# A change to a kernel

A Trainium2 kernel in Tile. Each change is traced through the code before it is run; then its result is given, and at the end why.

## The inputs

From the reference program:

~~~python
D_MODEL = 1024
BATCH = 1
SEQ = 1024
DEPTH = 1
CHUNK = 64
HEAD_DIM = 64
N_HEADS_A = 8
N_HEADS_B = 8
WIDTH_A = N_HEADS_A * HEAD_DIM
WIDTH_B = N_HEADS_B * HEAD_DIM
LEFT_CHUNKS = 8
BAND = (LEFT_CHUNKS + 1) * CHUNK
REL_CLIP = 256
N_REL = 2 * REL_CLIP + 1
SB_BLOCK = 128
D_FF = -(-8 * D_MODEL // (3 * 256)) * 256
IN_COLS = 3 * WIDTH_A + 3 * WIDTH_B + 2 * D_MODEL
DEEPNORM_ALPHA = (2 * DEPTH) ** 0.25
DEEPNORM_BETA = (8 * DEPTH) ** -0.25
LN_EPS = 1e-5
kernel_name = "hybrid_chunk_relbias_stickbreaking_deepnorm"
_drawn_inputs = setup_inputs
def setup_inputs(seed: int = 0) -> dict:
    key = jax.random.key(seed)
    ks = jax.random.split(key, 16)
    D = D_MODEL
    x = jax.random.normal(ks[0], (BATCH, SEQ, D), jnp.float32)
    w_in = jax.random.normal(ks[1], (DEPTH, D, IN_COLS), jnp.float32) * D ** -0.5
    col_scale = jnp.concatenate([
        jnp.ones((2 * WIDTH_A,)), jnp.full((WIDTH_A,), DEEPNORM_BETA),
        jnp.ones((2 * WIDTH_B,)), jnp.full((WIDTH_B,), DEEPNORM_BETA),
        jnp.ones((2 * D,))]).astype(jnp.float32)
    w_in = w_in * col_scale
    b_gate = 0.01 * jax.random.normal(ks[2], (DEPTH, 2 * D), jnp.float32)
    rel_bias = 0.1 * jax.random.normal(ks[3], (DEPTH, N_HEADS_A, N_REL), jnp.float32)
    w_proj_a = jax.random.normal(ks[4], (DEPTH, WIDTH_A, D), jnp.float32) * WIDTH_A ** -0.5
    w_proj_b = jax.random.normal(ks[5], (DEPTH, WIDTH_B, D), jnp.float32) * WIDTH_B ** -0.5
    w_out = jax.random.normal(ks[6], (DEPTH, D, D), jnp.float32) * (D ** -0.5 * DEEPNORM_BETA)
    ln1_g = 1.0 + 0.02 * jax.random.normal(ks[7], (DEPTH, D), jnp.float32)
    ln1_b = 0.02 * jax.random.normal(ks[8], (DEPTH, D), jnp.float32)
    w_ffn_in = jax.random.normal(ks[9], (DEPTH, D, 2 * D_FF), jnp.float32) * D ** -0.5
    w_ffn_out = jax.random.normal(ks[10], (DEPTH, D_FF, D), jnp.float32) * (D_FF ** -0.5 * DEEPNORM_BETA)
    ln2_g = 1.0 + 0.02 * jax.random.normal(ks[11], (DEPTH, D), jnp.float32)
    ln2_b = 0.02 * jax.random.normal(ks[12], (DEPTH, D), jnp.float32)
    return {"x": x, "w_in": w_in, "b_gate": b_gate, "rel_bias": rel_bias,
            "w_proj_a": w_proj_a, "w_proj_b": w_proj_b, "w_out": w_out,
            "ln1_g": ln1_g, "ln1_b": ln1_b, "w_ffn_in": w_ffn_in,
            "w_ffn_out": w_ffn_out, "ln2_g": ln2_g, "ln2_b": ln2_b}
def setup_inputs(seed=0):
    import zlib
    import numpy as np
    out = dict(_drawn_inputs(seed))
    spreads = {}
    factors = {'b_gate': 64.0,
     'rel_bias': 8.0,
     'w_proj_a': 3.309,
     'ln1_g': 2.749,
     'ln1_b': 2.86,
     'ln2_g': 7.991,
     'ln2_b': 8.159}
    for name, (base, spread) in spreads.items():
        noise = np.random.default_rng([zlib.crc32(name.encode()), seed]).standard_normal(out[name].shape)
        drawn = base * np.exp(spread * noise) if base else spread * noise
        out[name] = __import__('jax').numpy.asarray(drawn.astype(out[name].dtype))
    for name, factor in factors.items():
        out[name] = (out[name] * factor).astype(out[name].dtype)
    return out
~~~

## The kernel

This version passes the check below. Parts that the changes do not touch are left out, as marked.

~~~python
from contextlib import ExitStack
import numpy as np
import concourse.bacc as _bacc
import concourse.bass as bass
import concourse.tile as tile
from concourse import bass_utils, mybir
from concourse.masks import make_identity
from concourse._compat import with_exitstack
F32 = mybir.dt.float32
F32R = mybir.dt.float32r
AF = mybir.ActivationFunctionType
ALU = mybir.AluOpType
PSUM = bass.MemoryType.PSUM
DRAM = bass.MemoryType.DRAM
P = 128
S = 1024
D = 1024
KT = D // P
DH = 64
N_PAIR = 4
N_REL = 513
D_FF = 2816
NF = D_FF // P
ALPHA = 2.0 ** 0.25
EPS = 1e-5
BIG = 1e30
HW = 512
LO, HI = slice(0, HW), slice(HW, 2 * HW)
LAG = 2
LEAD = ((6, 8, 9, 9, 10, 10, 11, 11, 12, 12, 13, 13), (7, 8, 9, 9, 10, 10, 11, 11, 12, 12, 13, 14))
FILL = (18, 18, 18, 18, 18, 18, 18, 34, 40, 40, 39, 39, 40, 38, 38, 38)
AHEAD = 8
SLOTS = dict(bw=9, pt=4, yt=3, qs=2, kh=2, kl=2, v=2, gt=3, kp=4, op=8, xt=16)
BANKS = dict(mm=2, sc=2, tr=3, pv=1)
@with_exitstack
def hybrid_trunk_kernel(ctx: ExitStack, tc, x, xt, w_first, w_v, w_in, b_gate, rel_bias, w_proj,
                        w_out, ln1_g, ln1_b, w_ffn_in, w_ffn_out, ln2_g, ln2_b, out):
    nc = tc.nc
    cst = ctx.enter_context(tc.tile_pool(name="cst", bufs=1))
    sml = ctx.enter_context(tc.tile_pool(name="sml", bufs=4))
    ps = ctx.enter_context(tc.tile_pool(name="ps", bufs=1, space=PSUM))
    dr = ctx.enter_context(tc.tile_pool(name="dr", bufs=1, space=DRAM))
    pool = ctx.enter_context(tc.tile_pool(name="slots", bufs=1))
    def slot(tag, name, dtype=F32):
        return pool.tile([P, 1024], dtype, tag=tag, name=name, bufs=SLOTS[tag])
    turn_of = {}
    def cycle(tags, name, dtype=F32):
        turn_of[tags] = turn_of.get(tags, -1) + 1
        return slot(tags[turn_of[tags] % len(tags)], name, dtype)
    QKV = ("qs", "kh", "kl", "v")
    def bank(tag, name):
        return ps.tile([P, HW], F32, tag=tag, name=name, bufs=BANKS[tag])
    def dram(name, n):
        return [dr.tile([P, 1024], F32, name=f"{name}{i}") for i in range(n)]
    mm = nc.tensor.matmul
    tr = nc.tensor.transpose
    dma = nc.sync.dma_start
    ident = cst.tile([P, P], F32, name="ident")
    make_identity(nc, ident)
    neghalf = cst.tile([P, 1], F32, name="neghalf")
    nc.gpsimd.memset(neghalf, -0.5)
    bg = cst.tile([P, 16], F32, name="bg")
    q_dr = [dr.tile([2 * P, S], F32, name=f"q_dr{i}") for i in range(8)]
    k_dr = [dr.tile([2 * P, S], F32, name=f"k_dr{i}") for i in range(8)]
    v_dr = [dr.tile([P, 8192], F32, name=f"v_dr{i}") for i in range(2)]
# ... lines 66 to 68 left out
    x1_dr = dram("x1_dr", 8)
    h_dr = dram("h_dr", NF)
    SEVEN = [(f0, f0 + 2) for f0 in (2, 6, 10, 14)]
    ORDER = (1, 2, 6, 5, 7, 3, 4)
    s_dr = [[dram(f"s_dr{g}_{hf}_", 7) for hf in range(2)] for g in range(4)]
    rel_dr = dr.tile([8, 896], F32, name="rel_dr")
    def split(dst_h, dst_l, src):
        return (nc.scalar.copy(dst_h, src),
                nc.vector.tensor_tensor(dst_l, src, dst_h.bitcast(F32), ALU.subtract))
    def mm3(acc, pairs):
        n = len(pairs)
        i = 0
        for lh, ll, rh, rl in pairs:
            mm(acc, lh, rh, start=(i == 0), stop=False)
            mm(acc, lh, rl, start=False, stop=False)
            i += 1
            mm(acc, ll, rh, start=False, stop=(i == n))
    def prep_left(W, nm, src, tag="op", raw="gt"):
        L = W["L"] = slot(raw, f"wL{nm}")
        dma(L, src)
        W["hl"] = split_w(L, f"wl{nm}", tag)
    def split_w(raw, nm, tag):
        h = slot(tag, f"{nm}h", F32R)
        l = slot(tag, f"{nm}l", F32R)
        split(h, l, raw)
        return h, l
    def prep_right(W, nm, src, tag, tag_a=None):
        W["R"] = slot("gt", f"wR{nm}")
        dma(W["R"], src)
        right_sums_b(W, nm, tag)
        right_sums_a(W, nm, tag_a or tag)
    def right_sums_b(W, nm, tag):
        sub = ALU.subtract
        L, R = W["L"], W["R"]
        ta = slot("kp", f"ta{nm}")
        tb = slot("kp", f"tb{nm}")
        nc.vector.tensor_tensor(ta[:, LO], R[:, LO], L[:, LO], sub)
        nc.vector.tensor_tensor(tb[:, LO], R[:, HI], ta[:, LO], sub)
        nc.vector.tensor_tensor(tb[:, HI], L[:, HI], tb[:, LO], sub)
        W["hb"] = split_w(tb, f"wb{nm}", tag)
        W["ta"] = ta
    def right_sums_a(W, nm, tag):
        R, ta = W["R"], W["ta"]
        nc.vector.tensor_tensor(ta[:, HI], R[:, HI], R[:, LO], ALU.subtract)
        W["ha"] = split_w(ta, f"wa{nm}", tag)
    def prep_last(W, nm, tag):
        c = slot(tag, f"wc{nm}", F32R)
        split(c[:, LO], c[:, HI], W["R"][:, HI])
        W["c"] = c
    def product(acc, W, ops, p, first):
        if p == 3:
            wh, wl = W["c"][:, LO], W["c"][:, HI]
# ... lines 121 to 124 left out
        for kt in range(4):
# ... lines 126 to 130 left out
    added = []
    def pair_steps(nm, W, ops, c, done, xtag="mm"):
        st = {}
        def begin(key, tag, p):
            st[key] = bank(tag, f"{key}{nm}")
            product(st[key], W, ops, p, True)
        def add(dst, src):
            added[:] = [nc.vector.tensor_tensor(dst, src, dst, ALU.add)]
        def p1():
            begin("sx", xtag, 1)
            nc.scalar.copy(c("11"), st["sx"])
        def p2():
            begin("sy", "sc", 2)
            add(c("11"), st["sy"])
            done("11", None)
        def p6():
            product(st["sx"], W, ops, 6, False)
            nc.scalar.copy(c("12"), st["sx"])
        def p5():
            begin("sz", "sc", 5)
            nc.scalar.copy(c("22"), st["sz"])
        def p7():
            product(st["sx"], W, ops, 7, False)
            add(c("22"), st["sx"])
            done("22", None)
        def p3():
            product(st["sz"], W, ops, 3, False)
            add(c("12"), st["sz"])
            done("12", None)
        def p4():
            product(st["sx"], W, ops, 4, False)
            done("21", st["sx"])
# ... lines 163 to 167 left out
    V_AT = 5
    work.insert(V_AT, ("v",))
    N_GATE, N_SQUASHED = 5, 4
    work += [("g", j, 24 + j, 32 + j) for j in range(N_GATE)]
    Wa = [dict() for _ in work]
    def left(i):
        prep_left(Wa[i], f"p{i}", w_in[work[i][2]])
    def right(i):
        prep_right(Wa[i], f"p{i}", w_in[work[i][3]], "op")
        prep_last(Wa[i], f"p{i}", "kp")
    sops = {}
    s_tags = iter(["bw"] * 9 + ["pt"] * 4 + ["yt"] * 3)
    for kt in range(4):
# ... lines 181 to 186 left out
    def x_part(k, cs):
        return xraw[k][:, cs]
    warm = cst.tile([P, 256], F32, name="warm")
    nc.vector.memset(warm, 0.0)
    warm_ps = bank("mm", "warm")
    for _ in range(4):
# ... lines 193 to 199 left out
    def x_in(ks, cs):
        for k in ks:
            dma(xraw[k][:, cs], xt[int(cs == HI), k])
    def split_x(k, cs):
        return split(xh[k][:, cs], xl[k][:, cs], x_part(k, cs))
    def in_order(instructions):
        for ins in instructions:
            tc.keep_in_program_order(ins)
# ... lines 208 to 212 left out
        cs = (LO, HI)[j % 2]
# ... lines 214 to 219 left out
    def s_sums(kt):
        a_lo, a_hi, b_lo, b_hi = (x_part(k, cs) for k in (kt, kt + 4) for cs in (LO, HI))
        s24 = slot("kp", f"s24_{kt}")
        put = nc.vector.tensor_tensor
        put(b_hi, a_hi, b_hi, ALU.add)
        put(s24[:, LO], b_hi, a_lo, ALU.subtract)
        put(s24[:, HI], b_lo, s24[:, LO], ALU.subtract)
        put(b_lo, a_lo, a_hi, ALU.subtract)
        split(*sops["s24", kt], s24)
    def s13_split(kt, cs, src):
        split(*(t[:, cs] for t in sops["s13", kt]), x_part(kt + 4, src))
    def s_op(nm, half):
        return [tuple(t[:, half] for t in sops[nm, kt]) for kt in range(4)]
# ... lines 233 to 236 left out
    def small_inputs():
        rel_sb = cycle(QKV, "rel_sb")[0:8, 0:896]
        rel_in = cycle(QKV, "rel_in")[0:8, 0:N_REL]
        dma(rel_in, rel_bias)
        nc.vector.tensor_copy(rel_sb[:, 383:896], rel_in[:, ::-1])
        nc.vector.tensor_copy(rel_sb[:, 0:383], rel_in[:, 512:513].to_broadcast([8, 383]))
        dma(rel_dr, rel_sb)
        dma(bg, b_gate)
    def store_hl(d, hi, lo):
        for h in range(2):
            rows = slice(h * DH, (h + 1) * DH)
            dma(d[h * P:h * P + DH], hi[rows].bitcast(F32))
            dma(d[h * P + DH:(h + 1) * P], lo[rows])
    def project_plain(i):
        pair = work[i][1]
        accs = {(side, half.start): bank("pv" if side and half == HI else "tr",
                                         f"plain{side}_{half.start}")
                for half in (LO, HI) for side in range(2)}
        def part(side, half, k, first, last):
            o = (k // 2 % 2) * HW + side * 2 * P + (k % 2) * P
            wh, wl = (t[:, o:o + P] for t in w0hl[k // 4])
            for n, (lw, rx) in enumerate(((wh, xh), (wh, xl), (wl, xh))):
                mm(accs[side, half.start], lw, rx[k][:, half], start=(first and n == 0),
                   stop=(last and n == 2))
# ... lines 261 to 263 left out
        for side in range(2):
            for k in order_k:
                part(side, HI, k, k == 0, k == KT - 1)
        def take():
            for side, (scale, d) in enumerate(((-0.125, q_dr), (1.0, k_dr))):
                h = cycle(("qs", "kl"), f"hi{side}_{i}", F32R)
                t = cycle(("qs", "kl"), f"lo{side}_{i}")
                for half in (LO, HI):
                    acc = accs[side, half.start]
                    nc.scalar.activation(h[:, half], acc, AF.Copy, scale=scale)
                    nc.vector.scalar_tensor_tensor(t[:, half], acc, scale,
                                                   h[:, half].bitcast(F32),
                                                   ALU.mult, ALU.subtract)
                store_hl(d[pair], h, t)
# ... lines 278 to 281 left out
        def tile_of(side):
            if side not in tl:
                tl[side] = cycle(("qs", "kl") if i < 3 and side == "1" else QKV, f"c{side}_{i}")
            return tl[side]
        def c(name):
            return tile_of(name[1])[:, (LO, HI)[int(name[0]) - 1]]
        def out_qk(side):
            scale = (-0.125 if pair < 4 else 0.125) if side == "1" else 1.0
            t = tl[side]
            h = cycle(QKV, f"hi{side}_{i}", F32R)
            nc.scalar.activation(h, t, AF.Copy, scale=scale)
            nc.vector.scalar_tensor_tensor(t, t, scale, h.bitcast(F32), ALU.mult, ALU.subtract)
            d = (q_dr, k_dr)[side == "2"]
            store_hl(d[pair], h, t)
        def out_g(side):
            col = (int(side) - 1) * 8 + pair
            if pair < N_SQUASHED:
                nc.scalar.activation(tl[side], tl[side], AF.Sigmoid, bias=bg[:, col:col + 1])
            dma(g_dr[2 * pair + int(side) - 1], tl[side])
        out = dict(qk=out_qk, g=out_g)[kind]
        def done(name, acc):
            if name == "21":
                nc.scalar.copy(c("21"), acc)
                out("1")
            elif name == "12":
                out("2")
# ... lines 308 to 310 left out
    def v_load():
        for n, (blk, tags) in enumerate(((0, ("gt", "gt")), (3, ("gt", "kp")), (2, ("kp", "kp")))):
            for h, tag in enumerate(tags):
                v_src[n][h] = slot(tag, f"wv{blk}_{h}")
        again = [slot("kp", "wv1_60"), cycle(QKV, "wv1_61")]
        for n, blk in ((0, 0), (2, 2), (1, 3)):
            for h in range(2):
                dma(v_src[n][h], w_v[blk, h])
        for h in range(2):
            dma(again[h], w_v[1, h])
        v_src.append(again)
    def v_prepare(p):
        put, sub = nc.vector.tensor_tensor, ALU.subtract
        v_ops[p] = []
        for h in range(2):
            X, U, Z, Y = (v_src[n][h] for n in range(4))
# ... lines 327 to 339 left out
    def v_steps():
        bx, by, tiles = [None] * 4, [None] * 4, {}
        def spread(ap):
            return ap.rearrange("p (n c) -> p n c", n=8)
        def tile_of(name, j):
            if (name, j) not in tiles:
                tiles[name, j] = cycle(QKV, f"vc{name}_{j}")
            o = spread(tiles[name, j])
            return o[:, :, 0:DH].bitcast(F32R), o[:, :, DH:P]
        def done(name, j, src):
            hi, lo = tile_of(name, j)
            split(hi, lo, src)
            br, t = int(name in ("12", "22")), j + 4 * int(name[0] == "2")
            dma(v_dr[br][:, t * 1024:(t + 1) * 1024], tiles[name, j])
        def step(p, following):
            accs = by if p in (2, 5, 3) else bx
            first = p in (1, 2, 5)
            def run():
                if following:
                    v_prepare(following)
                if first:
                    for j in range(4):
                        tag = ("mm", "mm", "sc", "sc")[j] if accs is by else ("tr", "tr", "tr", "pv")[j]
                        accs[j] = bank(tag, f"v{p}_{j}")
                for h in range(2):
                    for j in range(4):
                        for i in range(2):
                            kt = 2 * h + i
                            xh_, xl_ = (x[:, j * P:(j + 1) * P] for x in ops_x[p][kt])
                            wh, wl = (w[:, (LO, HI)[i]] for w in v_ops[p][h])
                            for n, (a, b) in enumerate(((xh_, wh), (xh_, wl), (xl_, wh))):
                                mm(accs[j], a, b, start=(first and kt == n == 0),
                                   stop=(kt == 3 and n == 2), skip_group_check=True)
                for j in range(4):
                    acc = spread(accs[j])
                    if p == 4:
                        done("21", j, acc)
                        continue
                    name = {1: "11", 2: "11", 6: "12", 3: "12", 5: "22", 7: "22"}[p]
                    raw = tile_of(name, j)[1]
                    if p in (1, 6, 5):
                        nc.scalar.copy(raw, acc)
                    else:
                        nc.vector.tensor_tensor(raw, acc, raw, ALU.add)
                        done(name, j, raw)
            return run
        order = (1, 2, 6, 5, 7, 3, 4)
        return [step(p, q) for p, q in zip(order, order[1:] + (None,))]
    def aside_work(i):
        if i == 2:
            small_inputs()
        if i >= len(work) - 9:
            store_proj(i - len(work) + 9)
    def run_pairs(steps, left, right, also=lambda i: None, first=2, aside=lambda i: None,
                  then=lambda: None, wide=None, then_right=None):
        n = len(steps)
        for j in range(first):
            steps[j][0]()
            steps[j][1]()
        then()
        for i in range(n):
            rest = steps[i][2:] if i < first else steps[i]
            for j, p in enumerate(rest):
                p()
                if i == wide:
                    if j == 5:
                        left(i + 1)
                    if j == 6:
                        right(i + 1)
                        left(i + 2)
                    continue
                if j == 0 and i + 1 < n and i + 1 != then_right:
                    right(i + 1)
                if j == 2 and i + 2 == then_right:
                    right(i + 2)
                if j == 1 and i + 2 < n and wide not in (i + 1, i + 2):
                    left(i + 2)
                aside(i)
            also(i)
    def begin_w(srcs, name, raw, hl, lo_eng):
        r = raw(f"wr_{name}")
        srcs = srcs if isinstance(srcs, list) else [(slice(0, 1024), srcs)]
        for cs, src in srcs:
            dma(r[:, cs], src)
        def end(tied=False):
            hi = hl(f"wh_{name}", F32R)
            lo = hl(f"wl_{name}", F32R)
            for ins in (nc.scalar.copy(hi, r),
                        lo_eng.tensor_tensor(lo, r, hi.bitcast(F32), ALU.subtract)):
                if tied:
                    tc.keep_in_program_order(ins)
            return hi, lo
        return end
    def load_w(*args):
        return begin_w(*args)()
    wp_dr = [dram(f"wp_dr{i}_", 2) for i in range(8)]
    def store_proj(i):
        br, cc = divmod(i, 4)
        take = lambda name, dtype=F32: cycle(QKV, name, dtype)
        srcs = [(cs, w_proj[2 * cc + j][:, br * HW:(br + 1) * HW])
                for j, cs in enumerate((LO, HI))]
        for d, t in zip(wp_dr[i], load_w(srcs, f"proj{i}", take, take, nc.vector)):
            dma(d, t.bitcast(F32))
    def of(tag):
        return lambda name, dtype=F32: slot(tag, name, dtype)
    def begin_gate(i, lo_eng):
        return begin_w(w_in[24 + (i % 2) * 8 + i // 2], f"g{i}", of("op"), of("op"), lo_eng)
    def gate(i, w, half_way, freed=None):
        gt = slot("gt", f"gate{i}")
        acc = [bank("mm", f"gps{i}_{hf}") for hf in range(1 if freed is None else 2)]
        def part(hf, k):
            ks = slice(k * P, (k + 1) * P)
            for j, (lw, rx) in enumerate(((w[0], xh), (w[0], xl), (w[1], xh))):
                mm(acc[hf], lw[:, ks], rx[k][:, (LO, HI)[hf]], start=(k == j == 0),
                   stop=(k == KT - 1 and j == 2))
                yield 1.0
        def take(hf):
            nc.scalar.copy(gt[:, (LO, HI)[hf]], acc[hf])
        if freed is None:
            for hf in range(2):
                if hf:
                    acc.append(bank("mm", f"gps{i}_1"))
                    half_way()
                for k in range(KT):
                    yield from part(hf, k)
                take(hf)
        else:
            half_way()
# ... lines 468 to 479 left out
    def left_again(i):
        Wa[i]["L"] = slot("gt", f"wLp{i}")
        dma(Wa[i]["L"], w_in[work[i][2]])
    take = project_plain(0)
# ... lines 484 to 493 left out
    def rest_of_start():
        right_sums_a(Wa[1], "p1", "op")
        for kt in range(4):
            s13_split(kt, LO, HI)
        for kt in range(4):
            s13_split(kt, HI, LO)
        prep_last(Wa[1], "p1", "kp")
    def right_or_v(i):
        if i + 1 == V_AT:
            v_load()
            v_prepare(1)
        else:
            right(i + 1)
# ... lines 507 to 524 left out
    def load_v(hd):
        n = 2 * hd["i"] + hd["h"]
        t = slot("v", f"v{n}", F32R)
        hd["v"] = t.rearrange("p (t c) -> p t c", t=8)
        src = v_dr[n // 8].rearrange("p (t n c) -> p n t c", t=8, n=8)
        dma(hd["v"].bitcast(F32), src[:, n % 8])
    def scores(name, hd, b, c0, n):
        q = hd["qs"][:, b * P:(b + 1) * P]
        ksl = slice(b * P + c0, b * P + c0 + n)
        sc = bank("sc", name)
        mm(sc[:, 0:n], q, hd["kh"][:, ksl], start=True, stop=False)
        mm(sc[:, 0:n], q, hd["kl"][:, ksl], start=False, stop=True)
        return sc
    def weight_tiles(nm, g):
        if g == 0:
            return [slot("bw", f"w_{nm}_{i}") for i in range(4)]
        t = [slot("bw", f"w_{nm}_{i}") for i in range(2)]
        return [t[0][:, 0:512], t[0][:, 512:896], t[1][:, 0:256], t[1][:, 256:384]]
    def rel_bias_tile(hd):
# ... lines 544 to 546 left out
        dma(braw[:, 0:640],
            bass.AP(tensor=src.tensor, offset=src.offset, ap=[[1, P], [1, 640]]))
        def end(tied=True):
            bias = hd["bias"] = slot("kp", f"bias{head}")
            ins = nc.scalar.activation(bias[:, 0:640], braw[:, 0:640][:, ::-1], AF.Copy, scale=-1.0)
            if tied:
                tc.keep_in_program_order(ins)
            eng = nc.vector if tied else nc.gpsimd
            eng.memset(bias[0:DH, 576:640], BIG)
            eng.memset(bias[DH:P, 0:DH], BIG)
        return end
    undivided = []
    def flush_soft():
        while undivided:
            undivided.pop()()
    def soft_block(hd, b, s):
# ... lines 563 to 565 left out
        st = sml.tile([P, 4], F32, name=f"st_{nm}", tag="st", bufs=8)
# ... lines 567 to 577 left out
        def divide():
            nc.vector.reciprocal(st[:, 3:4], st[:, 2:3])
            nc.gpsimd.tensor_scalar(s[:, 0:w], s[:, 0:w], st[:, 3:4], 0.0, ALU.mult, ALU.add)
        undivided.append(divide)
    aside = []
    def ident_ps():
        if not aside:
            aside.append(bank("tr", "ident_ps"))
            nc.vector.memset(aside[0], 0.0)
            nc.vector.tensor_copy(aside[0][:, 0:P], ident)
        return aside[0]
# ... lines 589 to 610 left out
    def value_steps(hd, g, wt):
        br, h = hd["br"], hd["h"]
        reach = (4, 8)[br]
        q0 = 4 * g
# ... lines 615 to 618 left out
        for i, kb in enumerate(kbs):
# ... lines 620 to 623 left out
            def turn(kb=kb, lo_q=lo_q, hi_q=hi_q, n=n, pts=pts):
                tp = bank("tr", f"tp_{nm}_{kb}")
                for qb in range(lo_q, hi_q + 1):
                    tr(tp[:, (qb - lo_q) * P:(qb - lo_q + 1) * P],
                       wt[qb - q0][:, (kb - qb) * P:(kb - qb + 1) * P], ident)
                pt = slot("pt", f"pt_{nm}_{kb}", F32R)
                split(pt[:, 0:n], pt[:, HW:HW + n], tp[:, 0:n])
                pts.append(pt)
            def mult(i=i, kb=kb, lo_q=lo_q, n=n, pts=pts):
                v = hd["v"]
                if i == 0:
# ... lines 635 to 640 left out
                if last:
# ... lines 642 to 651 left out
                    else:
# ... lines 653 to 657 left out
                        dma(other[r, gs], both[(DH, 0)[h]:(P, DH)[h], gs])
                        def add():
                            nc.gpsimd.tensor_tensor(yt[r, gs], yt[r, gs], yv[r, gs], ALU.add)
                            if h == 1 and g == 1:
                                if hd["i"] > 4:
                                    for n, cs in ((6, LO), (8, HI)):
                                        later.append([n, lambda cs=cs: split_y(hd["i"], yt, cs)])
                                else:
                                    dma(y_dr[hd["i"]], yt)
# ... lines 667 to 679 left out
        def freed(k):
            if k < 4:
                ends[k] = begin_y(k)
            if 1 < k < 6:
                ends[k - 2](LO)
                pieces.append(lambda: ends[k - 2](HI))
            elif k > 5:
                pieces.pop(0)()
# ... lines 688 to 722 left out
    def begin_proj(br, cc):
        hl = [slot("op", f"wy{p}{br}_{cc}", F32R) for p in "hl"]
        for d, t in zip(wp_dr[4 * br + cc], hl):
            dma(t.bitcast(F32), d)
        return lambda: hl
    def begin_gA(c):
        t = slot("gt", f"gA{c}")
        dma(t, g_dr[2 * c])
        return t
    KEEP, kept = 5, {}
    yh, yl = [None] * 8, [None] * 8
    def begin_y(i):
        raw = slot("op", f"yraw{i}")
        dma(raw, y_dr[i])
        return lambda cs: split_y(i, raw, cs)
    def split_y(i, raw, cs):
        if yh[i] is None:
            yh[i] = slot("xt", f"yh{i}", F32R)
            yl[i] = slot("xt", f"yl{i}", F32R)
        hi, lo = yh[i][:, cs], yl[i][:, cs]
        tc.keep_in_program_order(nc.scalar.copy(hi, raw[:, cs]))
        tc.keep_in_program_order(
            nc.gpsimd.tensor_tensor(lo, raw[:, cs], hi.bitcast(F32), ALU.subtract))
    def squash(t, c, br):
        col = br * 8 + c
        if c >= N_SQUASHED:
            tc.keep_in_program_order(
                nc.scalar.activation(t, t, AF.Sigmoid, bias=bg[:, col:col + 1]))
    fill = fill_all()
    state = dict(t=0.0, done=False)
    def fill_until(t):
        while state["t"] < t and not state["done"]:
            try:
                state["t"] += next(fill)
            except StopIteration:
                state["done"] = True
# ... lines 759 to 761 left out
        def yt_of(i=i, ytile=ytile):
            if not ytile:
                ytile.append(slot("yt", f"yt{i}"))
            return ytile[0]
# ... lines 766 to 772 left out
                def unit(hd=hd, g=g, j=j, box=box):
                    if j == 0:
                        box.extend(weight_tiles(f"{'ab'[hd['br']]}{hd['n']}_{g}", g))
                    (soft_block, stick_block)[hd["br"]](hd, 4 * g + j, box[j])
# ... lines 777 to 788 left out
    for si, (hd, g, st, box) in enumerate(vsteps):
# ... lines 790 to 799 left out
        early = hd["br"] == 0 and st == LAG - 1 and len(pend) == LAG
        if early and g == 1:
            pend.pop(0)()
        while wi < min(hidx * 8 + LEAD[hd["br"]][pos], len(wunits)):
            wunits[wi]()
            wi += 1
        if si == 0:
            goal += AHEAD
            heads[1]["end_bias"](False)
            fill_until(goal)
        if st == 0:
            steps_of[(hidx, g)] = value_steps(hd, g, box)
        turn, mult = steps_of[(hidx, g)][st]
        for item in list(later):
            item[0] -= 1
            if item[0] == 0:
                later.remove(item)
                item[1]()
        turn()
        last = goal
        goal += FILL[hidx] / nhead
        fill_until(0.5 * (last + goal))
        if early and g == 0:
            pend.pop(0)()
        pend.append(mult)
        wait = hd["br"] == 0 and st == LAG
        while len(pend) > LAG + wait:
            pend.pop(0)()
        fill_until(goal)
    for m_ in pend:
        m_()
    fill_until(1e9)
    mh, ml = [], []
    for c in range(8):
        m_slot = of("bw") if c < 4 else lambda name, dtype: cycle(QKV, name, dtype)
        mh.append(m_slot(f"mh{c}", F32R))
        ml.append(m_slot(f"ml{c}", F32R))
    acc_t = [slot(tag, f"acc{tt}") for tt, tag in enumerate(["pt"] * 4 + ["yt"] * 3 + ["bw"])]
    wo_ends, wo = [], []
    for n, c in enumerate((6, 7, 5, 4, 0, 1, 2, 3)):
        if n % 2 == 0:
            w = next_w
            if n < 6:
                next_w = begin_proj(1, (2, 0, 1)[n // 2])()
        gB = slot("kp", f"gB{c}")
        dma(gB, g_dr[2 * c + 1])
        squash(gB, c, 1)
        if c in kept:
            mA = kept[c]
        else:
            mA = slot("op", f"mA{c}")
            dma(mA, m_dr[c])
        for hf, cs in enumerate((LO, HI)):
            acc = bank("sc", f"yBps{c}_{hf}")
            mm3(acc, [(w[0][:, ks], w[1][:, ks], yh[4 + k][:, cs], yl[4 + k][:, cs])
                      for k, ks in ((k, slice((c % 2) * HW + k * P, (c % 2) * HW + (k + 1) * P))
                                    for k in range(4))])
            nc.vector.tensor_tensor(gB[:, cs], acc, gB[:, cs], ALU.mult)
            nc.vector.tensor_tensor(mA[:, cs], gB[:, cs], mA[:, cs], ALU.add)
            split(mh[c][:, cs], ml[c][:, cs], mA[:, cs])
        if wo_ends:
            wo.append(wo_ends.pop()(True))
        if 2 < n < 7:
            wo_ends.append(begin_w(w_out[(n - 3) * P:(n - 2) * P, :], f"o0_{n - 3}", of("gt"),
                                   of("xt"), nc.vector))
    def bcast(src, t):
        dma(t, bass.AP(tensor=src.tensor, offset=src.offset, ap=[[0, P], [1, D]]))
        return t
    def layer_norm(t, g, b, name, quick, done=lambda cs: None, n_st=2):
        st = sml.tile([P, 24], F32, name=f"bn_{name}", tag="bn")
        mv = sml.tile([P, 3], F32, name=f"mv_{name}", tag="mv")
        w = D // n_st
        for j in range(n_st):
            nc.vector.bn_stats(st[:, 6 * j:6 * j + 6], t[:, j * w:(j + 1) * w])
        nc.vector.bn_aggr(mv[:, 0:2], st[:, 0:6 * n_st])
        nc.vector.tensor_scalar(mv[:, 2:3], mv[:, 1:2], EPS, None, ALU.add)
        nc.gpsimd.tensor_tensor(mv[:, 2:3], mv[:, 2:3], neghalf, ALU.pow)
        nc.vector.scalar_tensor_tensor(t, t, mv[:, 0:1], g, ALU.subtract, ALU.mult)
        if quick:
            for cs in (LO, HI):
                nc.vector.scalar_tensor_tensor(t[:, cs], t[:, cs], mv[:, 2:3], b[:, cs],
                                               ALU.mult, ALU.add)
                done(cs)
        else:
            nc.scalar.activation(t, t, AF.Copy, scale=mv[:, 2:3])
            nc.gpsimd.tensor_tensor(t, t, b, ALU.add)
            done(slice(0, D))
    ops_1 = {p: [] for p in range(1, 8)}
    x1raw, x1low, ops_21 = [], [], []
    def x1_operands(hf, acc_t):
        for kt in range(4):
            tps = []
            for k in (kt, kt + 4):
                tp = bank("tr", f"x1ps{hf}_{k}")
                for j in range(4):
                    ins = tr(tp[:, j * P:(j + 1) * P],
                             acc_t[4 * hf + j][:, k * P:(k + 1) * P], ident)
                    if j == k == 0:
                        tc.keep_in_program_order(ins)
                tps.append(tp)
            if hf == 0:
                raw = slot("op", f"x1raw{kt}")
                for i in range(2):
                    o = slot("xt", f"x1A1{i}_{kt}", F32R)
                    split(o[:, LO], o[:, HI], tps[i])
                    nc.scalar.copy(raw[:, (LO, HI)[i]], tps[i])
                    ops_1[1 + i].append((o[:, LO], o[:, HI]))
                x1raw.append(raw)
            else:
                low = slot("kp", f"x1low{kt}")
                for i, (o, to) in enumerate(((cycle(QKV, f"x1A21_{kt}", F32R), ops_21),
                                             (slot("pt", f"x1A22_{kt}", F32R), ops_1[4]))):
                    split(o[:, LO], o[:, HI], tps[i])
                    nc.scalar.copy(low[:, (LO, HI)[i]], tps[i])
                    to.append((o[:, LO], o[:, HI]))
                x1low.append(low)
        if hf == 0:
            return
        put, sub = nc.vector.tensor_tensor, ALU.subtract
        def split_two(src, pa, pb, tags, kt):
            h = cycle(tags, f"x1S{pa}{pb}h_{kt}", F32R)
            l = cycle(tags, f"x1S{pa}{pb}l_{kt}", F32R)
            split(h, l, src)
            ops_1[pa].append((h[:, LO], l[:, LO]))
            ops_1[pb].append((h[:, HI], l[:, HI]))
        for kt in range(4):
            raw, low = x1raw[kt], x1low[kt]
            put(low[:, HI], low[:, LO], low[:, HI], ALU.add)
            put(low[:, LO], raw[:, LO], low[:, LO], sub)
            put(raw[:, LO], low[:, HI], raw[:, LO], sub)
            put(raw[:, HI], raw[:, HI], raw[:, LO], sub)
            split_two(raw, 6, 3, ("xt",), kt)
        for kt in range(4):
            split_two(x1low[kt], 7, 5, QKV, kt)
    for tt in range(8):
        dma(acc_t[tt], x[tt * P:(tt + 1) * P, :])
    g1 = bcast(ln1_g, slot("kp", "ln1g"))
    b1 = bcast(ln1_b, slot("kp", "ln1b"))
    Wf = [dict() for _ in range(NF)]
    def left_f(f):
        prep_left(Wf[f], f"f{f}", w_ffn_in[f], "bw" if f == 2 else "op")
    def right_f(f):
        prep_right(Wf[f], f"f{f}", w_ffn_in[NF + f], "bw")
        if f > 1:
            prep_last(Wf[f], f"f{f}", "op")
    def plain_half(half, x1, between=lambda: None):
        accs = []
        for key, tag in (("hl", "mm"), ("hr", "sc")):
            accs.append(bank(tag, f"plain{key}_{half.start}f"))
            wh, wl = Wf[0][key]
            mm3(accs[-1], [(wh[:, k * P:(k + 1) * P], wl[:, k * P:(k + 1) * P], *x1[k])
                           for k in (0, 4, 1, 5, 2, 6, 3, 7)])
            if key == "hl":
                between()
        gt0, h0 = first_h
        nc.scalar.activation(gt0[:, half], accs[0], AF.Silu)
        nc.vector.tensor_tensor(h0[:, half], accs[1], gt0[:, half], ALU.mult)
    def plain_rest():
        plain_half(HI, ops_21 + ops_1[4])
        dma(h_dr[0], first_h[1])
    def up_steps(f):
        tl = {}
        def c(name):
            if name == "12":
                if "h" not in tl:
                    tl["h"] = cycle(("yt", "yt", "yt", "bw"), f"h{f}")
                return tl["h"][:, LO]
            if "t" not in tl:
                tl["t"] = slot(("yt", "yt", "bw")[f] if f < 3 else "kp", f"gt{f}")
            return tl["t"][:, LO if name == "11" else HI]
        def done(name, acc):
# ... lines 971 to 974 left out
            elif name == "21":
# ... lines 976 to 982 left out
                else:
                    dma(h_dr[f], h)
        return pair_steps(f"f{f}", Wf[f], ops_1, c, done, "pv" if f == 2 else "mm")
    pair_of = {f + d: (g, i) for g, fs in enumerate(SEVEN) for i, f in enumerate(fs)
               for d in range(2)}
    h_tiles, pieces = {}, []
    def left_sums(f):
        g, i = pair_of[f]
        a, b = h_tiles.pop(f), h_tiles.pop(f + 1)
        def out(p, src):
            def piece():
                o = slot("op", f"sl{f}_{p}", F32R)
                o4 = o.rearrange("p (t k c) -> p t k c", t=2, k=2)
                split(o4[:, :, 0, :], o4[:, :, 1, :], src.rearrange("p (t c) -> p t c", t=2))
                for hf, cs in enumerate((LO, HI)):
                    dma(s_dr[g][hf][ORDER.index(p)][:, i * HW:(i + 1) * HW],
                        o[:, cs].bitcast(F32))
            return piece
        def put(dst, in0, in1, op):
            return lambda: nc.vector.tensor_tensor(dst, in0, in1, op)
        a_lo, a_hi, b_lo, b_hi = a[:, LO], a[:, HI], b[:, LO], b[:, HI]
        return [out(1, a_lo), out(4, b_hi),
                put(b_hi, a_hi, b_hi, ALU.add), put(a_hi, a_lo, a_hi, ALU.subtract),
                out(5, b_hi), put(a_lo, b_hi, a_lo, ALU.subtract), out(2, b_lo),
                out(7, a_hi), put(b_lo, b_lo, a_lo, ALU.subtract), out(6, a_lo), out(3, b_lo)]
    def next_piece(i):
        if pieces:
            pieces.pop(0)()
    for half_k in range(2):
        if half_k == 1:
            wo = [load_w(w_out[(4 + j) * P:(5 + j) * P, :], f"o1_{j}", of("gt"), of("xt"),
                         nc.vector) for j in range(4)]
            left_f(0)
            R0 = slot("gt", "wRf0")
            dma(R0, w_ffn_in[NF])
            Wf[0]["hr"] = split_w(R0, "wrf0", "bw")
            left_f(1)
            right_f(1)
        for tt in range(8):
            ts_ = slice(tt * P, (tt + 1) * P)
            for hf, cs in enumerate((LO, HI)):
                acc = bank("mm" if hf == 0 else "sc", f"ops{half_k}_{tt}_{hf}")
                mm3(acc, [(mh[4 * half_k + j][:, ts_], ml[4 * half_k + j][:, ts_],
                           wo[j][0][:, cs], wo[j][1][:, cs]) for j in range(4)])
                nc.vector.scalar_tensor_tensor(
                    acc_t[tt][:, cs], acc_t[tt][:, cs], ALPHA if half_k == 0 else 1.0, acc,
                    ALU.mult, ALU.add)
            if half_k == 1:
                layer_norm(acc_t[tt], g1, b1, f"1_{tt}", tt % 4 >= 2)
                dma(x1_dr[tt], acc_t[tt])
                if tt == 4:
                    x1_operands(0, acc_t)
                if tt == 3:
                    left_f(2)
    first_h = []
    def second_half():
        x1_operands(1, acc_t)
        first_h.extend(slot("yt", n) for n in ("gt0", "h0"))
    plain_half(LO, ops_1[1] + ops_1[2], second_half)
    prep_last(Wf[1], "f1", "op")
    run_pairs([up_steps(f) for f in range(1, NF)], lambda i: left_f(i + 1) if i > 1 else None,
              lambda i: right_f(i + 1), first=2, aside=next_piece, then=plain_rest)
    acc_t = [slot("op", f"x1_{tt}") for tt in range(8)]
    def load_plain(f0, f1, tags):
        hs = []
        take = lambda name, dtype: cycle(tags, name, dtype)
        for f in range(f0, f1):
            hs.append(load_w(h_dr[f], f"h{f}", of("gt"), take, nc.vector) +
                      load_w(w_ffn_out[f * P:(f + 1) * P, :], f"fo{f}", of("gt"), take,
                             nc.vector))
        return hs
    def down_plain(hs, tt, evac, cuts=((0, HW), (HW, D))):
        ts_ = slice(tt * P, (tt + 1) * P)
        for n, (c0, c1) in enumerate(cuts):
            cs = slice(c0, c1)
            acc = bank(("mm", "tr", "sc")[n], f"fps{hs[0][0].name}_{tt}_{n}")[:, 0:c1 - c0]
            mm3(acc, [(hh[:, ts_], hl[:, ts_], oh[:, cs], ol[:, cs]) for hh, hl, oh, ol in hs])
            evac(acc_t[tt][:, cs], acc)
    def add_to(dst, acc):
        nc.vector.tensor_tensor(dst, acc, dst, ALU.add)
    def right_sums(g, Ws, tags):
        def take(name):
            return cycle(tags, name, F32R)
        def split_to(W, key, src, nm):
            W[key] = take(f"{nm}h"), take(f"{nm}l")
            split(*W[key], src)
        def load(f, tag, cs):
            t = slot(tag, f"wd{tag}{f}")
            for j, dst in enumerate((LO, HI)):
                dma(t[:, dst], w_ffn_out[(f + j) * P:(f + j + 1) * P, cs])
            return t
        sub = ALU.subtract
        put = nc.vector.tensor_tensor
        for f, W in zip(SEVEN[g], Ws):
            L, R = load(f, "gt", LO), load(f, "yt", HI)
# ... lines 1078 to 1092 left out
    def load_left(g, hf):
        ls = {}
        for n, p in enumerate(ORDER):
            t = ls[p] = cycle(LEFT, f"sd{g}_{hf}_{p}", F32R)
            dma(t.bitcast(F32), s_dr[g][hf][n])
        return ls
    def down_seven(g, hf, Ws, ls, between):
        bx, by = {}, {}
# ... lines 1101 to 1127 left out
    LEFT = ("bw",) * 4 + ("kp",) + ("bw",) * 5 + ("kp",) * 3
    right_tags = [QKV * 2 + ("pt",) * 4 + ("xt",) * 2, ("xt",) * 14]
    first = load_plain(0, 2, ("bw", "bw", "kp", "kp", "bw", "bw", "bw", "kp"))
    Wd = [[dict(), dict()] for _ in SEVEN]
    make = right_sums(0, Wd[0], right_tags[0])
    for tt in range(8):
# ... lines 1134 to 1136 left out
        for _ in range(2):
# ... lines 1138 to 1143 left out
        for hf in range(2):
# ... lines 1145 to 1150 left out
    for tt in range(8):
# ... lines 1152 to 1156 left out
def granules(w):
    k, n = w.shape[0] // P, w.shape[1] // P
    return np.ascontiguousarray(w.reshape(k, P, n, P).transpose(2, 1, 0, 3).reshape(n, P, k * P))
# ... lines 1160 to 1173 left out
        w_out=arr["w_out"], ln1_g=arr["ln1_g"], ln1_b=arr["ln1_b"],
        w_ffn_in=granules(arr["w_ffn_in"]), w_ffn_out=arr["w_ffn_out"],
        ln2_g=arr["ln2_g"], ln2_b=arr["ln2_b"])
    return {n: np.ascontiguousarray(a) for n, a in arrs.items()}
def kernel(**inputs):
    arrs = layout(inputs)
    nc = _bacc.Bacc("TRN2", target_bir_lowering=False, num_devices=1,
                     dynamic_dma_scratch_size=1024)
    ap = {n: nc.dram_tensor(f"in_{n}_dram", a.shape, mybir.dt.from_np(a.dtype),
                            kind="ExternalInput").ap() for n, a in arrs.items()}
    o = nc.dram_tensor("out_0_dram", (1, S, D), F32, kind="ExternalOutput").ap()
    with tile.TileContext(nc) as tc:
        hybrid_trunk_kernel(tc, **ap, out=o[0])
    r = bass_utils.run_bass_kernel_spmd(
        nc, [{f"in_{n}_dram": a for n, a in arrs.items()}], core_ids=[0])
    return np.ascontiguousarray(r.results[0]["out_0_dram"][:, ::-1, :])
~~~

## The check

Each version is built for the chip and then run in the instruction-level simulator with its race detector on. The run must end, and the outputs must be finite and agree with the reference within bounds. A version can fail by a data race, a semaphore race, a deadlock, NaN or inf, wrong values, a read of memory that it has not written, or a refusal by the build. The simulator fills memory that was never written with NaN and refuses most reads of bytes that still belong to an earlier tile. Tile gives a tile its slot at its first write; tiles of one tag take their slots in the order in which the code first writes them, while other ready work may be reordered; a deadlock over slots is found when the kernel is built.

## Change 1, to the kernel above

~~~diff
--- before.py
+++ after.py
@@ -390,6 +390,8 @@
             small_inputs()
         if i >= len(work) - 9:
             store_proj(i - len(work) + 9)
+            if i > 4:
+                store_wo(*divmod(i - 5, 2))
     def run_pairs(steps, left, right, also=lambda i: None, first=2, aside=lambda i: None,
                   then=lambda: None, wide=None, then_right=None):
         n = len(steps)
@@ -432,6 +434,27 @@
         return end
     def load_w(*args):
         return begin_w(*args)()
+    wo_dr = {n: dram(f"wo_dr{n}_", 4)
+             for n in ("11", "12", "21", "22", "t1", "t2", "t3", "t4")}
+    def store_wo(kt, sums):
+        take = lambda name, dtype=F32: cycle(QKV, f"wo{name}{kt}_{sums}", dtype)
+        put, sub = nc.vector.tensor_tensor, ALU.subtract
+        a, b = take("a"), take("b")
+        for t, c in ((a, kt + 4), (b, kt)):
+            dma(t, w_out[c * P:(c + 1) * P, :])
+        names = (("11", "12"), ("21", "22"))
+        if sums:
+            put(a[:, LO], a[:, HI], a[:, LO], sub)
+            put(a[:, HI], b[:, HI], a[:, HI], sub)
+            put(b[:, HI], b[:, HI], a[:, LO], sub)
+            put(b[:, LO], b[:, LO], b[:, HI], sub)
+            names = (("t1", "t3"), ("t4", "t2"))
+        for raw, blks in zip((a, b), names):
+            hl = [take(f"{blks[0]}{q}", F32R) for q in "hl"]
+            split(*hl, raw)
+            for t, o in zip(hl, (0, 2)):
+                for n, cs in zip(blks, (LO, HI)):
+                    dma(wo_dr[n][o + kt // 2][:, (LO, HI)[kt % 2]], t[:, cs].bitcast(F32))
     wp_dr = [dram(f"wp_dr{i}_", 2) for i in range(8)]
     def store_proj(i):
         br, cc = divmod(i, 4)
@@ -829,13 +852,43 @@
     for m_ in pend:
         m_()
     fill_until(1e9)
-    mh, ml = [], []
-    for c in range(8):
-        m_slot = of("bw") if c < 4 else lambda name, dtype: cycle(QKV, name, dtype)
-        mh.append(m_slot(f"mh{c}", F32R))
-        ml.append(m_slot(f"ml{c}", F32R))
-    acc_t = [slot(tag, f"acc{tt}") for tt, tag in enumerate(["pt"] * 4 + ["yt"] * 3 + ["bw"])]
-    wo_ends, wo = [], []
+    m_high = [None] * 8
+    raw_22 = slot("bw", "m22")
+    m_first = [slot("pt", f"m1_{kt}", F32R) for kt in range(4)]
+    m_ab = [[None] * 4 for _ in range(2)]
+    acc_t = [slot("yt", f"acc{tt}") for tt in range(3)]
+    def quarter(q):
+        return slice(q * 2 * P, (q + 1) * 2 * P)
+    def m_sums(kt, a, b):
+        put, sub = nc.vector.tensor_tensor, ALU.subtract
+        g, (q0, q1, q2, q3) = m_first[kt], (quarter(q) for q in range(4))
+        split(g[:, q2], g[:, q3], b[:, q0])
+        nc.scalar.copy(raw_22[:, quarter(kt)], b[:, q1])
+        put(b[:, q1], a[:, q1], b[:, q1], ALU.add)
+        put(a[:, q1], a[:, q0], a[:, q1], sub)
+        put(a[:, q0], b[:, q1], a[:, q0], sub)
+        put(b[:, q0], b[:, q0], a[:, q0], sub)
+        for n, t in enumerate((a, b)):
+            o = m_ab[n][kt] = slot("bw", f"m{'ab'[n]}_{kt}", F32R)
+            split(o[:, LO], o[:, HI], t[:, LO])
+    def m_op(p, kt):
+        if p in (1, 2):
+            q = 0 if p == 1 else 2
+            return m_first[kt][:, quarter(q)], m_first[kt][:, quarter(q + 1)]
+        if p == 4:
+            return tuple(t[:, quarter(kt)] for t in ops_22)
+        o, q = {6: (m_ab[0], 0), 7: (m_ab[0], 1), 3: (m_ab[1], 0), 5: (m_ab[1], 1)}[p]
+        return o[kt][:, quarter(q)], o[kt][:, quarter(q + 2)]
+    wo, m_raw = {}, {}
+    def load_wo(name, tag, js=(0, 1)):
+        tiles = wo.setdefault(name, [None] * 4)
+        for j in js:
+            for o in (j, j + 2):
+                tiles[o] = slot(tag, f"wo{name}_{o}", F32R)
+                dma(tiles[o].bitcast(F32), wo_dr[name][o])
+    def wo_op(name, kt):
+        cs = (LO, HI)[kt % 2]
+        return tuple(wo[name][kt // 2 + o][:, cs] for o in (0, 2))
     for n, c in enumerate((6, 7, 5, 4, 0, 1, 2, 3)):
         if n % 2 == 0:
             w = next_w
@@ -856,12 +909,21 @@
                                     for k in range(4))])
             nc.vector.tensor_tensor(gB[:, cs], acc, gB[:, cs], ALU.mult)
             nc.vector.tensor_tensor(mA[:, cs], gB[:, cs], mA[:, cs], ALU.add)
-            split(mh[c][:, cs], ml[c][:, cs], mA[:, cs])
-        if wo_ends:
-            wo.append(wo_ends.pop()(True))
-        if 2 < n < 7:
-            wo_ends.append(begin_w(w_out[(n - 3) * P:(n - 2) * P, :], f"o0_{n - 3}", of("gt"),
-                                   of("xt"), nc.vector))
+        m_raw[c] = mA
+        t = m_high[c] = cycle(QKV, f"mo{c}", F32R)
+        split(t[:, LO], t[:, HI], mA[:, HI])
+        if c < 4:
+            m_sums(c, m_raw[c + 4], mA)
+        else:
+            g = m_first[c - 4]
+            split(g[:, quarter(0)], g[:, quarter(1)], mA[:, quarter(0)])
+        if n in (2, 4):
+            load_wo(("11", "21")[n // 2 - 1], "xt")
+    load_wo("t2", "op")
+    for tt in range(3):
+        dma(acc_t[tt], x[tt * P:(tt + 1) * P, :])
+    load_wo("t1", "op")
+    load_wo("22", "xt")
     def bcast(src, t):
         dma(t, bass.AP(tensor=src.tensor, offset=src.offset, ap=[[0, P], [1, D]]))
         return t
@@ -931,8 +993,6 @@
             split_two(raw, 6, 3, ("xt",), kt)
         for kt in range(4):
             split_two(x1low[kt], 7, 5, QKV, kt)
-    for tt in range(8):
-        dma(acc_t[tt], x[tt * P:(tt + 1) * P, :])
     g1 = bcast(ln1_g, slot("kp", "ln1g"))
     b1 = bcast(ln1_b, slot("kp", "ln1b"))
     Wf = [dict() for _ in range(NF)]
@@ -1008,32 +1068,71 @@
     def next_piece(i):
         if pieces:
             pieces.pop(0)()
-    for half_k in range(2):
-        if half_k == 1:
-            wo = [load_w(w_out[(4 + j) * P:(5 + j) * P, :], f"o1_{j}", of("gt"), of("xt"),
-                         nc.vector) for j in range(4)]
-            left_f(0)
-            R0 = slot("gt", "wRf0")
-            dma(R0, w_ffn_in[NF])
-            Wf[0]["hr"] = split_w(R0, "wrf0", "bw")
-            left_f(1)
-            right_f(1)
-        for tt in range(8):
-            ts_ = slice(tt * P, (tt + 1) * P)
-            for hf, cs in enumerate((LO, HI)):
-                acc = bank("mm" if hf == 0 else "sc", f"ops{half_k}_{tt}_{hf}")
-                mm3(acc, [(mh[4 * half_k + j][:, ts_], ml[4 * half_k + j][:, ts_],
-                           wo[j][0][:, cs], wo[j][1][:, cs]) for j in range(4)])
-                nc.vector.scalar_tensor_tensor(
-                    acc_t[tt][:, cs], acc_t[tt][:, cs], ALPHA if half_k == 0 else 1.0, acc,
-                    ALU.mult, ALU.add)
-            if half_k == 1:
-                layer_norm(acc_t[tt], g1, b1, f"1_{tt}", tt % 4 >= 2)
-                dma(x1_dr[tt], acc_t[tt])
+    def more_acc(tag):
+        tt = len(acc_t)
+        acc_t.append(slot(tag, f"acc{tt}"))
+        dma(acc_t[tt], x[tt * P:(tt + 1) * P, :])
+    def take_in(tt, cs, acc, scale=ALPHA):
+        nc.vector.scalar_tensor_tensor(acc_t[tt][:, cs], acc_t[tt][:, cs], scale, acc,
+                                       ALU.mult, ALU.add)
+    def norm_1(tt, quick):
+        layer_norm(acc_t[tt], g1, b1, f"1_{tt}", quick)
+        dma(x1_dr[tt], acc_t[tt])
+    bx, by = {}, {}
+    for p in (1, 2, 6, 5, 3, 7, 4):
+        first = p in (1, 2, 5)
+        name = {1: "11", 2: "21", 3: "22", 4: "t4", 5: "t1", 6: "t2", 7: "t3"}[p]
+        t0, cs, scale = {1: (0, LO, ALPHA), 2: (0, LO, 1.0), 6: (0, HI, ALPHA), 5: (2, HI, ALPHA),
+                         3: (0, HI, 1.0), 7: (2, HI, 1.0), 4: (2, LO, ALPHA)}[p]
+        for j in range(2):
+            accs = by if p in (2, 5, 3) else bx
+            if first:
+                accs[j] = bank({1: "mm", 2: "sc", 5: "tr"}[p], f"ops{p}_{j}")
+            for kt in range(4):
+                lh, ll = (t[:, j * P:(j + 1) * P] for t in m_op(p, kt))
+                wh, wl = wo_op(name, kt)
+                for n, (a, b) in enumerate(((lh, wh), (lh, wl), (ll, wh))):
+                    mm(accs[j], a, b, start=(first and kt == n == 0), stop=(kt == 3 and n == 2),
+                       skip_group_check=True)
+            take_in(t0 + j, cs, accs[j], scale)
+            if p in (3, 4):
+                norm_1(t0 + j, False)
+        if p == 2:
+            ops_22 = [slot("pt", f"m22{q}", F32R) for q in "hl"]
+            split(*ops_22, raw_22)
+            more_acc("bw")
+        elif p == 6:
+            load_wo("t3", "op")
+        elif p == 5:
+            load_wo("t4", "op")
+            load_wo("12", "xt")
+        elif p == 3:
+            for _ in range(4):
+                more_acc("pt")
+    left_f(0)
+    R0 = slot("gt", "wRf0")
+    dma(R0, w_ffn_in[NF])
+    Wf[0]["hr"] = split_w(R0, "wrf0", "bw")
+    left_f(1)
+    right_f(1)
+    for hf, cs in enumerate((LO, HI)):
+        for tt in range(4, 8):
+            acc = bank(("mm", "sc")[hf], f"ops{tt}_{hf}")
+            o = (tt - 4) * P
+            pairs = []
+            for blk in range(2):
+                for kt in range(4):
+                    t = m_high[(kt + 4, kt)[blk]]
+                    pairs.append((t[:, o:o + P], t[:, HW + o:HW + o + P],
+                                  *wo_op(f"{blk + 1}{hf + 1}", kt)))
+            mm3(acc, pairs)
+            take_in(tt, cs, acc)
+            if hf == 1:
+                norm_1(tt, tt > 5)
                 if tt == 4:
                     x1_operands(0, acc_t)
-                if tt == 3:
-                    left_f(2)
+        if hf == 0:
+            left_f(2)
     first_h = []
     def second_half():
         x1_operands(1, acc_t)
~~~

### Trace

1. The diff, hunk by hunk.
 - `aside_work` also calls `store_wo(*divmod(i - 5, 2))`.
 - `store_wo` and `wo_dr` are new: eight names of four DRAM tiles each. Each call takes six `QKV` tiles and writes halves of four DRAM blocks.
 - The merge drops `mh`/`ml` and the eight-tile `acc_t`. It adds `raw_22` (bw), `m_first` (4 pt), `m_ab` (8 bw), `acc_t[0..2]` (yt), and the helpers `m_sums`, `m_op`, `load_wo`, `wo_op`.
 - In the channel loop each `mA` is kept as `m_raw[c]`, and `m_high[c]` goes to `QKV`. `load_wo` loads into xt, then into op and xt after the loop.
 - The `dma(acc_t[tt], x...)` loop after `x1_operands` is removed.
 - The output product becomes seven block products on banks mm, sc and tr for tokens 0 to 511, and a plain product for tt 4 to 7. `more_acc` places acc3 in bw and acc4 to acc7 in pt.

2. Is the algebra right? `store_wo` makes a = [B11|B12] from rows kt+4 and b = [B21|B22] from rows kt. The sums give a LO = B12-B11 (t1), a HI = B22-B12 (t3), b HI = B22-t1 (t2), b LO = B21-t2 (t4, negated). `m_sums` gives b q1 = A21+A22, a q1 = A11-A21, a q0 = S1-A11, b q0 = A12-S2. `m_op` gives 6 to S2, 7 to S3, 3 to S4, 5 to S1. Names and factors match.

3. Are the accumulations right? bx holds P1, then P1+P6, then +P7, then +P4 with its negated factor. acc0/1 LO gets ALPHA·x+P1, then P2. acc0/1 HI gets ALPHA·x+(P1+P6), then P5+P3. acc2/3 HI gets ALPHA·x+P5, then P1+P6+P7. acc2/3 LO gets the last bx. All four are complete before `norm_1`. The two mm banks belong to bx alone throughout, and `start` is true only at p 1, so the written-bits stay set, as the Trainium skill's PSUM page requires for a matmul without `first_mm` to add.

4. Are all `wo_dr` bytes written before the loads? The header of `work` is left out; the eight `q_dr` pairs, one v entry and five gates suggest length 14, so `len(work) - 9` = 5. `store_proj(i - 5)` indexes eight `wp_dr` entries, so i runs 5 to 12. Then `divmod` gives (0,0), (0,1), a middle (2,0) at i=9, and last (3,1). Each writes `o + kt // 2` in half `kt % 2`, exactly where `wo_op` reads. Every name is covered.

5. Could `store_wo` block itself on QKV? Its six tiles fall on tags X, X+1, X+2, X+3, X, X+1, at most two of one tag, and each tag has two slots. The pair's own tiles have their last reads before `also(i)`. Eight calls take 48 turns, a multiple of four, so the later phase is unchanged. No cycle comes from here.

6. op in the channel loop: two `begin_proj` pairs take 4 slots, mA4 one and mA0 one, 6 of 8. The home of `kept` is in left-out lines. Even with three kept tiles in op, mA0 could wait for the n=4,5 weights: the c=1 matmuls need only yh, w and sc banks, and those are freed by the gB multiply. That does not close a cycle. After the loop t2+t1 fill 8; t3 follows P6 and t4 follows P5, so each waits on earlier code.

7. xt: yh/yl[4..7] hold 8, "11" and "21" take 8. "22" and "12" follow the release of yh/yl. "11" and "21" have their last reads at hf 0, which leaves 8 slots for the x1A1 tiles while "12" and "22" live. It fits.

8. bw: raw_22 plus eight m_ab is 9. acc3 needs a tenth, but `split(*ops_22, raw_22)` precedes `more_acc("bw")`. Later: acc3 1, hr 2, right_f(1) 4, left_f(2) 2, again 9. Closed.

9. pt during the products: m_first uses 4; its last reads are p 1 and p 2, then ops_22 takes 2. At p 3 acc4 and acc5 take the other two, and acc6 and acc7 wait for ops_22, last read at p 4. P4's weights t4 were requested at p 5, before these accumulators, so P4 depends on none of them. The wait ends, and all four pt slots hold acc4 to acc7.

10. Who needs pt next? `x1_operands(1, acc_t)` is unchanged: its second operand is `slot("pt", f"x1A22_{kt}", F32R)`, one per kt. Formerly pt held acc0 to acc3, last transposed by `x1_operands(0)`, while acc4 to acc6 sat in yt and acc7 in bw. Now the tiles being transposed are the four owners of pt. Each `acc_t[4 + j]` is read at k = kt and kt+4 for all kt, so its last readers are the kt=3 transposes.

11. Can the kt=3 transposes run before x1A22_0 has a slot? tr has three banks.
 - kt=0: two banks. The first is drained into x1A21_0 (QKV) and low. The second must be read by `split(o[:, LO], o[:, HI], tps[1])`, whose o is x1A22_0; no pt slot is free, so this bank stays held.
 - kt=1: the first is drained; the second waits on x1A22_1. Two banks are held.
 - kt=2: the first passes through the third bank and frees it; the second takes it and waits on x1A22_2. Three are held.
 - kt=3: the first `bank("tr", ...)` finds none.
 The transposes that would release acc4 to acc7 wait for a tr bank, the tr banks wait for the x1A22 splits, and those wait for a pt slot held by acc4 to acc7.

12. Could reordering break the ring? No other release feeds it: each tp is freed only by its split and copy, and each acc only by its k=3 and k=7 transposes. Even the most favourable order stalls: four second-half banks must wait undrained, plus room for the first halves, against three banks.

13. Rest of the tail: first_h takes yt from acc0 to acc2, last read by `x1_operands(0)`; sound. New operands are VectorE/ScalarE reads of PSUM or SBUF work, and GpSimd gets no PSUM operand.

14. Weighing: arithmetic, DRAM coverage and the op, xt and bw counts hold. The pt/tr ring is met on every schedule and is over slots, so the forecast is that building the kernel ends in a deadlock.

Verdict before the run: it deadlocks (chance of passing: 4 in 100).

### Result

The version deadlocked.

~~~text
DeadlockException: Deadlock detected!
Tile x1A22_0_8245 (needed by I-8249, InstTensorCopy from kernel.py::76) is waiting for a slot of tag 'pt' of pool 'slots' (bufs=4); all of that tag's slots are held by acc4_7758, acc5_7760, acc6_7762, acc7_7764.
Tile x1ps1_3_8290 (needed by I-8291, InstMatmult from kernel.py::957) is waiting for a slot of tag 'tr' of pool 'ps' (bufs=3); all of that tag's slots are held by x1ps1_4_8238, x1ps1_5_8257, x1ps1_6_8276.
Tile wRf3_8611 (needed by I-8612, InstDMACopy from kernel.py::97) is waiting for a slot of tag 'gt' of pool 'slots' (bufs=3); all of that tag's slots are held by wLf2_7978, wLf3_8549, wRf2_8516.
Tile wlf3h_8551 (needed by I-8553, InstTensorCopy from kernel.py::76) is waiting for a slot of tag 'op' of pool 'slots' (bufs=8); all of that tag's slots are held by wcf1_8386, wcf2_8532, wlf0h_7842, wlf0l_7843, x1raw0_8031, x1raw1_8050, x1raw2_8069, x1raw3_8088.
If the tiles on a line above must be live at the same time, raise bufs= for their tag or give some of them another tag.
  line 1284, in kernel: with tile.TileContext(nc) as tc:
~~~

## Trying a fix

Step 11 of the trace found this ring. In the message acc4 to acc7 hold all four 'pt' slots that x1A22_0 needs, and x1ps1_4, x1ps1_5 and x1ps1_6 hold the three 'tr' banks that x1ps1_3 needs. The gt and op lines are likely waits that follow from it.

~~~diff
--- before.py
+++ after.py
@@ -971,5 +971,6 @@
                 low = slot("kp", f"x1low{kt}")
                 for i, (o, to) in enumerate(((cycle(QKV, f"x1A21_{kt}", F32R), ops_21),
-                                             (slot("pt", f"x1A22_{kt}", F32R), ops_1[4]))):
+                                             (slot(("yt", "yt", "yt", "bw")[kt], f"x1A22_{kt}", F32R),
+                                              ops_1[4]))):
                     split(o[:, LO], o[:, HI], tps[i])
                     nc.scalar.copy(low[:, (LO, HI)[i]], tps[i])
@@ -1023,8 +1024,8 @@
             if name == "12":
                 if "h" not in tl:
-                    tl["h"] = cycle(("yt", "yt", "yt", "bw"), f"h{f}")
+                    tl["h"] = slot("pt", f"h{f}")
                 return tl["h"][:, LO]
             if "t" not in tl:
-                tl["t"] = slot(("yt", "yt", "bw")[f] if f < 3 else "kp", f"gt{f}")
+                tl["t"] = slot("pt" if f < 3 else "kp", f"gt{f}")
             return tl["t"][:, LO if name == "11" else HI]
         def done(name, acc):
@@ -1137,5 +1138,5 @@
     def second_half():
         x1_operands(1, acc_t)
-        first_h.extend(slot("yt", n) for n in ("gt0", "h0"))
+        first_h.extend(slot("pt", n) for n in ("gt0", "h0"))
     plain_half(LO, ops_1[1] + ops_1[2], second_half)
     prep_last(Wf[1], "f1", "op")
~~~

x1A22 takes the three yt slots and the one bw slot that acc0 to acc3 leave after x1_operands(0), so the tr banks drain. gt0, h0, gt1, gt2 and the h tiles inherit the four pt slots of acc4 to acc7. bw keeps eight slots for two sets of right operands plus one for x1A22_3. Risks are left-out lines of up_steps that name yt, and a wrong value or race that the deadlock hid; a pass is likely. Chance of passing: 77 in 100.

The patched version passed the check.

The run confirms that the build finds slots for every tile and that the simulator's outputs are right; the patched version was not run on a chip. The patch cures the fault: `x1A22` follows acc0 to acc3 into `yt` and `bw`, and the two-way block product stays whole. In exchange `gt0`, `h0`, `gt1`, `gt2` and the `h` tiles, formerly in `yt` and `bw`, now share the four `pt` slots. No hunk was tested alone, and the forecast left `up_steps`' left-out lines open.

## Why change 1 failed

The rule is in the message and the slot rules of the check: a tile waits until a slot of its tag is free, and the counts come from `SLOTS` and `BANKS`. The same `x1A22` line stood in the kernel before the change, protected by `["pt"] * 4 + ["yt"] * 3 + ["bw"]`: `x1_operands(0, acc_t)` had already transposed the holders of `pt`.

On a chip. The build stops while the instructions are being ordered, so no program exists and nothing reaches a chip.

The trace in hindsight. The forecast was right. Steps 10 to 12 decided it.

One overstatement, in step 12: "each acc only by its k=3 and k=7 transposes". `dma(x1_dr[tt], acc_t[tt])` also reads each accumulator and must finish; the ring stands regardless.

Step 4 inferred the length of `work`, and step 6 left the home of `kept` open; both rest on left-out lines. The patched version keeps the algebra, the DRAM stores, the loads and the slot tags of the output product, so its pass supports steps 2 to 9 in the simulator. Step 13's `yt` for `first_h` no longer applies there: those tiles are in `pt`. No second fault showed.

To carry over. When tiles move between pool tags, check whether the step that reads them for the last time also allocates from their new tag, and count how many slots of other tags, here PSUM banks, must stay held until that last read.
